# A change to a kernel

A Trainium2 kernel in Tile. Each change is traced through the code before it is run; then its result is given, and at the end why.

## The inputs

From the reference program:

~~~python
D_MODEL = 1024
BATCH = 1
SEQ = 512
DEPTH = 2
CHUNK = 64
Q_BLOCK = 128
EPS = 1e-6
RET_HEADS = 4
RET_DK = 64
RET_DV = 64
RET_THETA = 10000.0
DIFF_HEADS = 4
DIFF_DK = 64
DIFF_DV = 2 * DIFF_DK
ROPE_THETA = 500000.0
ROPE_DIMS = DIFF_DK // 4
GLA_HEADS = 4
GLA_DK = 32
GLA_DV = 64
GLA_RANK = 16
GLA_TAU = 16.0
RET_W = RET_HEADS * RET_DV
DIFF_W = DIFF_HEADS * DIFF_DV
GLA_W = GLA_HEADS * GLA_DV
MIX_WIDTH = RET_W + DIFF_W + GLA_W
IN_SPLITS = (RET_HEADS * RET_DK, RET_HEADS * RET_DK, RET_W, RET_W,
             DIFF_HEADS * 2 * DIFF_DK, DIFF_HEADS * 2 * DIFF_DK, DIFF_W,
             GLA_HEADS * GLA_DK, GLA_HEADS * GLA_DK, GLA_W, GLA_RANK, GLA_W)
IN_WIDTH = sum(IN_SPLITS)
N_EXPERTS = 32
N_GROUPS = 8
EXPERTS_PER_GROUP = N_EXPERTS // N_GROUPS
TOP_K = 2
GROUP_SCORE_K = 2
D_EXPERT = 512
MOE_BLOCK = 256
kernel_name = "hybrid_ret_diff_gla_grouped_moe_adaln"
~~~

The reference program's inputs, by name, type and shape:

~~~text
x: float32 [1, 512, 1024]
c: float32 [1, 1024]
positions: int32 [1, 512]
w_mod: float32 [2, 1024, 6144]
b_mod: float32 [2, 6144]
norm1_g: float32 [2, 1024]
norm2_g: float32 [2, 1024]
w_in: float32 [2, 1024, 3344]
ret_norm_g: float32 [2, 64]
diff_q_g: float32 [2, 64]
diff_k_g: float32 [2, 64]
lam_q1: float32 [2, 64]
lam_k1: float32 [2, 64]
lam_q2: float32 [2, 64]
lam_k2: float32 [2, 64]
diff_sub_g: float32 [2, 128]
gla_w_a2: float32 [2, 16, 128]
gla_b_a: float32 [2, 128]
gla_norm_g: float32 [2, 64]
w_out: float32 [2, 1024, 1024]
router_w: float32 [1024, 32]
router_b: float32 [32]
w_gate: float32 [2, 32, 1024, 512]
w_up: float32 [2, 32, 1024, 512]
w_down: float32 [2, 32, 512, 1024]
~~~

## The kernel

This version passes the check below.

~~~python
import math
from contextlib import ExitStack
import numpy as np
import concourse.bass as bass
import concourse.tile as tile
from concourse.bass import ds
from concourse import mybir
from concourse._compat import with_exitstack
F32 = mybir.dt.float32
F32R = mybir.dt.float32r
I32 = mybir.dt.int32
U8 = mybir.dt.uint8
AF = mybir.ActivationFunctionType
OP = mybir.AluOpType
AX = mybir.AxisListType
ENG = mybir.EngineType
PSUM = bass.MemoryType.PSUM
DEPTH, S, D, NT, KD = 2, 512, 1024, 4, 8
NE, NG, FE = 32, 8, 512
EPS = 1e-6
NEG = -1.0e30
COLS = {"dq": (1024, 512), "dk": (1536, 512), "dv": (2048, 512), "rqk": (0, 512), "rvg": (512, 512),
        "gqkv": (2560, 512), "ga": (3072, 272)}
def _constants():
    c, a = {}, {}
    p = np.arange(128)
    s, t = p[:, None], p[None, :]
    c["ident"] = np.eye(128)
    c["iota"] = np.broadcast_to(np.arange(128.0), (128, 128))
    c["ustrict"] = (s < t)
    c["ones"] = np.ones((128, 128))
    c["gidx"] = np.broadcast_to(8.0 - np.arange(8.0), (128, 8))
    c["eidx"] = np.broadcast_to(32.0 - np.arange(32.0), (128, 32))
    ifr = np.float32(1.0) / (10000.0 ** (np.arange(32) / 32.0)).astype(np.float32)
    ifd = np.float32(1.0) / (500000.0 ** (np.arange(8) / 8.0)).astype(np.float32)
    c["ifreq"] = np.broadcast_to(np.concatenate([ifr, ifd]), (128, 40))
    lg = np.log(1.0 - 2.0 ** (-5.0 - np.arange(4.0)))
    c["rkdec"] = np.exp(lg[None, :] * (127.0 - p[:, None])) * 0.125
    g128 = np.zeros((128, 2))
    q = np.zeros((128, 2, 128))
    for hp in range(2):
        for b in range(2):
            q[b * 64:(b + 1) * 64, hp] = np.exp(lg[2 * hp + b] * (p + 1.0))[None]
            g128[b * 64:(b + 1) * 64, hp] = np.exp(lg[2 * hp + b] * 128.0)
    c["rg128"] = g128
    d = np.exp(lg[:, None, None] * np.abs(t - s)) * ((s // 64) <= (t // 64)) * 0.125
    a["rdec"] = np.stack([np.stack([d[2 * hp + b] for hp in range(2)]) for b in range(2)]).transpose(2, 0, 1, 3)
    a["rqdec"] = q
    w = np.zeros((128, 8, 128))
    for lv in range(7):
        L = 1 << lv
        m = (t // (2 * L)) * 2 * L + L - 1
        w[:, lv] = np.where(t > m, (s > m) & (s <= t), (s > t) & (s <= m))
    w[:, 7] = s <= t
    a["wexp"] = w
    a["wsuf"] = (s > t)
    a["pad"] = np.zeros((128, 128))
    a["dmask"] = np.concatenate([np.zeros((128, 384)), np.where((s < 64) & (t >= 64), NEG, 0.0)], 1)
    def pack(c):
        off, cols, n = {}, [], 0
        for k, v in c.items():
            v = np.ascontiguousarray(np.asarray(v, np.float32).reshape(128, -1))
            off[k] = (n, v.shape[1])
            cols.append(v)
            n += v.shape[1]
        return np.ascontiguousarray(np.concatenate(cols, 1)), off
    masks = [s == t]
    for lv in range(6):
        L = 1 << lv
        masks.append(((s // (2 * L)) == (t // (2 * L))) & ((s // L) != (t // L)))
    masks.append((s < 64) & (t >= 64))
    return pack(c), pack(a), np.ascontiguousarray(np.stack(masks, 1).astype(np.float32).reshape(128, -1))
(CONST, COFF), (CATT, AOFF), MASKS = _constants()
class _Pool:
    count = 0
    def __init__(self, pool):
        self.pool = pool
    def tile(self, shape, dt=F32, tag=None, **kw):
        _Pool.count += 1
        tag = tag or f"u{_Pool.count}"
        return self.pool.tile(shape, dt, tag=tag, name=f"{tag}_{_Pool.count}", **kw)
@with_exitstack
def hybrid_trunk(ctx: ExitStack, tc: tile.TileContext, x, c, positions, w_mod, b_mod, norm1_g, norm2_g, w_in,
                 ret_norm_g, diff_q_g, diff_k_g, lam_q1, lam_k1, lam_q2, lam_k2, diff_sub_g,
                 gla_w_a2, gla_b_a, gla_norm_g, w_out, router_w, router_b, w_gate, w_up, w_down,
                 const, catt, masks, out, dbg=None, depth=DEPTH, ngrp=NG, nslot=17):
    nc = tc.nc
    V, A, G, T, SP = nc.vector, nc.scalar, nc.gpsimd, nc.tensor, nc.sync
    cp = _Pool(ctx.enter_context(tc.tile_pool(name="const", bufs=1)))
    dr = _Pool(ctx.enter_context(tc.tile_pool(name="dram", bufs=1, space=bass.MemoryType.DRAM)))
    big = _Pool(ctx.enter_context(tc.tile_pool(name="big", bufs=nslot)))
    def slot(shape, dt=F32):
        return big.tile(shape, dt, tag="B8")
    def dump(name, ap):
        if dbg and name in dbg:
            SP.dma_start(dbg[name], ap)
    def bcast(src, n, parts=128):
        return bass.AP(tensor=src.tensor, offset=src.offset, ap=[[0, parts], [1, n]])
    def col(src):
        return src.rearrange("(p o) -> p o", o=1)
    K = cp.tile([128, CONST.shape[1]])
    SP.dma_start(K, const)
    X = cp.tile([128, NT, D])
    for i in range(NT):
        SP.dma_start(X[:, i], x[0, i * 128:(i + 1) * 128, :])
    MK = cp.tile([128, 8, 128], U8)
    mf = slot([128, 8, 128])
    A.dma_start(mf, masks.rearrange("p (l t) -> p l t", l=8))
    G.tensor_copy(MK, mf)
    def cst(name):
        o, n = COFF[name]
        return K[:, o:o + n]
    ident = cst("ident")
    one_c = cp.tile([128, 1])
    G.memset(one_c, 1.0)
    ones_r = cp.tile([1, 32])
    G.memset(ones_r, 1.0)
    cc = cp.tile([128, KD])
    A.dma_start(cc, c.rearrange("b (k p) -> p (b k)", p=128))
    posi = cp.tile([128, NT], I32)
    A.dma_start(posi, positions.rearrange("b (i p) -> p (b i)", p=128))
    rw = cp.tile([128, KD, NE])
    A.dma_start(rw, router_w.rearrange("(k p) e -> p k e", p=128))
    rb = cp.tile([128, NE])
    A.dma_start(rb, bcast(router_b, NE))
    gt2b = cp.tile([128, D])
    A.activation(cc, cc, AF.Silu)
    c32 = cp.tile([128, KD, 32])
    V.tensor_copy(c32, cc[:, :, None].to_broadcast([128, KD, 32]))
    RC = cp.tile([128, NT, 40])
    RS = cp.tile([128, NT, 40])
    def rotary_tables(w2):
        posf = w2([128, NT])
        V.tensor_copy(posf, posi)
        ang, k, r, t = [w2([128, NT, 40]) for n in range(4)]
        V.tensor_tensor(ang, posf[:, :, None].to_broadcast([128, NT, 40]),
                        cst("ifreq")[:, None, :].to_broadcast([128, NT, 40]), op=OP.mult)
        c1, c2 = 6.28125, float(np.float32(0.001934051513671875))
        c3 = 2.0 * math.pi - c1 - c2
        magic = 12582912.0
        for dst, ph in ((RS, 0.0), (RC, 0.25)):
            V.tensor_scalar(k, ang, 1.0 / (2.0 * math.pi), ph, op0=OP.mult, op1=OP.add)
            V.tensor_scalar(k, k, magic, None, op0=OP.add)
            V.tensor_scalar(k, k, -magic, None, op0=OP.add)
            V.tensor_scalar(r, k, -c1, None, op0=OP.mult)
            V.tensor_add(r, r, ang)
            for cx in (c2, c3):
                V.tensor_scalar(t, k, -cx, None, op0=OP.mult)
                V.tensor_add(r, r, t)
            if ph:
                V.tensor_scalar(r, r, math.pi / 2.0, None, op0=OP.add)
            V.tensor_scalar(r, r, 3.1415925, -3.1415925, op0=OP.min, op1=OP.max)
            A.activation(dst, r, AF.Sin)
    mods = dr.tile([depth, 6 * D])
    for l in range(depth):
        lam_init = 0.8 - 0.6 * math.exp(-0.3 * l)
        with ExitStack() as ps:
            rt = _Pool(ps.enter_context(tc.tile_pool(name=f"rt{l}", bufs=1)))
            att = ps.enter_context(ExitStack())
            sm = _Pool(att.enter_context(tc.tile_pool(name=f"sm{l}", bufs=1)))
            wk = _Pool(att.enter_context(tc.tile_pool(name=f"wk{l}", bufs=1)))
            pacc = _Pool(att.enter_context(tc.tile_pool(name=f"pacc{l}", bufs=1, space=PSUM)))
            pp = _Pool(att.enter_context(tc.tile_pool(name=f"pp{l}", bufs=1, space=PSUM)))
            ACC = pacc.tile([128, 4, 512])
            def bt():
                return pp.tile([128, 512], tag="t", bufs=2)
            def w4(shape, dt=F32):
                return wk.tile(shape, dt, tag="w4", bufs=4)
            def w2(shape, dt=F32):
                return wk.tile(shape, dt, tag="w2", bufs=8)
            def rsqrt(dst, ms, n):
                t = sm.tile([128, n], tag=f"rs{n}", bufs=2)
                A.activation(t, ms, AF.Ln)
                A.activation(dst, t, AF.Exp, scale=-0.5)
                V.tensor_mul(t, dst, dst)
                V.tensor_mul(t, t, ms)
                V.tensor_scalar(t, t, -0.5, 1.5, op0=OP.mult, op1=OP.add)
                V.tensor_mul(dst, dst, t)
            def mod_group(ml, g):
                br = slot([1, 2048])
                A.dma_start(br, b_mod[ml, g * 2048:(g + 1) * 2048].rearrange("(o n) -> o n", o=1))
                bank = bt()
                for k in range(KD):
                    wm = slot([128, 2048])
                    SP.dma_start(wm, w_mod[ml, k * 128:(k + 1) * 128, g * 2048:(g + 1) * 2048])
                    for j in range(4):
                        T.matmul(bank[32 * j:32 * j + 32, :], c32[:, k, :], wm[:, j * 512:(j + 1) * 512],
                                 start=(k == 0), stop=False)
                for j in range(4):
                    T.matmul(bank[32 * j:32 * j + 32, :], ones_r, br[:, j * 512:(j + 1) * 512], start=False, stop=True)
                mr = w2([128, 512])
                A.copy(mr, bank)
                A.dma_start(mods[ml, g * 2048:(g + 1) * 2048].rearrange("(j f) -> j f", j=4),
                            mr.rearrange("(j r) f -> j r f", j=4)[:, 0])
            if l == 0:
                rotary_tables(w2)
                mod_group(0, 0)
            CA = slot([128, 2048])
            A.dma_start(CA, catt[:, 0:2048])
            CB = slot([128, 2048])
            A.dma_start(CB[:, 0:512], catt[:, 2048:2560])
            gt1b = CB[:, 1024:2048]
            dmask = CB[:, 0:512]
            def catc(name):
                o, n = AOFF[name]
                return CA[:, o:o + n]
            g1 = sm.tile([128, KD])
            A.dma_start(g1, norm1_g[l].rearrange("(k p) -> p k", p=128))
            mgain = sm.tile([128, KD])
            for h in range(2):
                for b in range(2):
                    A.dma_start(mgain[64 * h:64 * h + 64, b:b + 1], col(ret_norm_g[l]))
                    A.dma_start(mgain[64 * h:64 * h + 64, 6 + b:7 + b], col(gla_norm_g[l]))
            dsg = sm.tile([128, 1])
            A.dma_start(dsg, col(diff_sub_g[l]))
            V.tensor_scalar(mgain[:, 2:6], dsg.to_broadcast([128, 4]), 1.0 - lam_init, None, op0=OP.mult)
            qkg = sm.tile([128, 2])
            rg16 = sm.tile([128, 2, 16])
            G.memset(qkg, 1.0)
            for n, gd in enumerate((diff_q_g, diff_k_g)):
                for h in range(2):
                    A.dma_start(qkg[64 * h + 16:64 * h + 64, n:n + 1], col(gd[l, 16:64]))
                A.dma_start(rg16[:, n], bcast(gd[l, 0:16], 16))
            lv = sm.tile([128, 4, 64])
            for n, ld in enumerate((lam_q1, lam_k1, lam_q2, lam_k2)):
                A.dma_start(lv[:, n], bcast(ld[l], 64))
            lt = sm.tile([128, 64])
            ls = sm.tile([128, 2])
            for n in range(2):
                V.tensor_tensor_reduce(out=lt, in0=lv[:, 2 * n], in1=lv[:, 2 * n + 1], scale=1.0, scalar=0.0,
                                       op0=OP.mult, op1=OP.add, accum_out=ls[:, n:n + 1])
            A.activation(ls, ls, AF.Exp)
            lam = sm.tile([128, 1])
            V.tensor_scalar(lam, ls[:, 0:1], ls[:, 1:2], lam_init, op0=OP.subtract, op1=OP.add)
            wa2 = sm.tile([17, 128])
            A.dma_start(wa2[0:16], gla_w_a2[l])
            A.dma_start(wa2[16:17], gla_b_a[l].rearrange("(o n) -> o n", o=1))
            sh1 = sm.tile([128, KD])
            sc1 = sm.tile([128, KD])
            A.dma_start(sh1, mods[l, 0:D].rearrange("(k p) -> p k", p=128))
            A.dma_start(sc1, mods[l, D:2 * D].rearrange("(k p) -> p k", p=128))
            V.scalar_tensor_tensor(sc1, sc1, 1.0, g1, op0=OP.add, op1=OP.mult)
            ss = sm.tile([128, NT])
            for i in range(NT):
                junk = w4([128, D])
                A.activation(junk, X[:, i], AF.Square, accum_out=ss[:, i:i + 1])
            V.tensor_scalar(ss, ss, 1.0 / D, EPS, op0=OP.mult, op1=OP.add)
            rstd = sm.tile([128, NT])
            rsqrt(rstd, ss, NT)
            xn = [slot([128, 2, D]) for _ in range(2)]
            for i in range(NT):
                V.tensor_scalar(xn[i // 2][:, i % 2], X[:, i], rstd[:, i:i + 1], None, op0=OP.mult)
            hhi = [slot([128, 4, 512], F32R) for _ in range(2)]
            hlo = [slot([128, 4, 512], F32R) for _ in range(2)]
            for k in range(KD):
                b = bt()
                for i in range(NT):
                    T.transpose(b[:, i * 128:(i + 1) * 128], xn[i // 2][:, i % 2, k * 128:(k + 1) * 128], ident)
                hf = w2([128, 512])
                V.tensor_scalar(hf, b, sc1[:, k:k + 1], sh1[:, k:k + 1], op0=OP.mult, op1=OP.add)
                A.copy(hhi[k // 4][:, k % 4], hf)
                V.tensor_sub(hlo[k // 4][:, k % 4], hf, hhi[k // 4][:, k % 4])
            def project(src, n, ah, al, done):
                for kh in range(2):
                    raw = slot([128, 4, n])
                    SP.dma_start(raw, src[kh * 512:(kh + 1) * 512].rearrange("(k p) f -> p k f", p=128))
                    for q in range(2):
                        hl = slot([128, 2, 2, n], F32R)
                        hi, lo = hl[:, 0], hl[:, 1]
                        A.copy(hi, raw[:, 2 * q:2 * q + 2])
                        V.tensor_sub(lo, raw[:, 2 * q:2 * q + 2], hi)
                        for i in range(NT):
                            tk = slice(i * 128, (i + 1) * 128)
                            for k in range(2):
                                for n3, (a, w) in enumerate(((ah, hi), (ah, lo), (al, hi))):
                                    T.matmul(ACC[:, i, :n], a[kh][:, 2 * q + k, tk], w[:, k, :],
                                             start=(kh == 0 and q == 0 and k == 0 and n3 == 0),
                                             stop=(kh == 1 and q == 1 and k == 1 and n3 == 2))
                            if kh == 1 and q == 1:
                                done(i, ACC[:, i, :n])
            P = {}
            def in_chunk(name):
                c0, n = COLS[name]
                pt = slot([128, NT, n])
                P[name] = pt
                def done(i, ps_):
                    if i % 2:
                        V.tensor_copy(pt[:, i], ps_)
                    else:
                        A.copy(pt[:, i], ps_)
                project(w_in[l, :, c0:c0 + n], n, hhi, hlo, done)
                dump(f"p_{name}_{l}", pt)
            qkT = {}
            rq = sm.tile([128, NT, 8])
            def diff_prep(n):
                pt = P[("dq", "dk")[n]]
                pf = pt.rearrange("p i n -> p (i n)")
                pg = pf.rearrange("p (g d) -> p g d", d=64)
                sq = slot([128, 2048])
                G.tensor_mul(sq, pf, pf)
                ms = sm.tile([128, NT * 8], tag="dms")
                V.tensor_reduce(ms, sq.rearrange("p (g d) -> p g d", d=64), axis=AX.X, op=OP.add)
                V.tensor_scalar(ms, ms, 1.0 / 64, EPS, op0=OP.mult, op1=OP.add)
                rr = sm.tile([128, NT * 8], tag="drr")
                rsqrt(rr, ms, NT * 8)
                if n == 0:
                    V.tensor_scalar(rq.rearrange("p i g -> p (i g)"), rr, 0.125, None, op0=OP.mult)
                else:
                    V.tensor_tensor(pg, pg, rr[:, :, None].to_broadcast([128, NT * 8, 64]), op=OP.mult)
                xg = w2([128, NT * 8, 16])
                G.tensor_tensor(xg, pg[:, :, 0:16], rg16[:, n][:, None, :].to_broadcast([128, NT * 8, 16]), op=OP.mult)
                tt = w2([128, 2, NT, 8, 8])
                t1, t2 = tt[:, 0], tt[:, 1]
                xv = xg.rearrange("p (i g) d -> p i g d", i=NT)
                pv = pt.rearrange("p i (g d) -> p i g d", d=64)
                cb = RC[:, :, 32:40][:, :, None, :].to_broadcast([128, NT, 8, 8])
                sb = RS[:, :, 32:40][:, :, None, :].to_broadcast([128, NT, 8, 8])
                G.tensor_tensor(t1, xv[:, :, :, 0:8], cb, op=OP.mult)
                G.tensor_tensor(t2, xv[:, :, :, 8:16], sb, op=OP.mult)
                G.tensor_tensor(pv[:, :, :, 0:8], t1, t2, op=OP.subtract)
                G.tensor_tensor(t1, xv[:, :, :, 0:8], sb, op=OP.mult)
                G.tensor_tensor(t2, xv[:, :, :, 8:16], cb, op=OP.mult)
                G.tensor_tensor(pv[:, :, :, 8:16], t1, t2, op=OP.add)
                tT = slot([128, 4, 512])
                for h in range(4):
                    b = bt()
                    for i in range(NT):
                        T.transpose(b[:, i * 128:(i + 1) * 128], pt[:, i, h * 128:(h + 1) * 128], ident)
                    A.activation(tT[:, h], b, AF.Copy, scale=qkg[:, n:n + 1])
                qkT[n] = tT
            def diff_tile(i):
                L = 128 * (i + 1)
                o = pp.tile([128, 512], tag="o", bufs=1)
                for h in range(4):
                    mx = sm.tile([128, 2], tag="mx", bufs=2)
                    nb = sm.tile([128, 2], tag="nb", bufs=2)
                    su = sm.tile([128, 2], tag="su", bufs=2)
                    es = []
                    for cc_ in range(2):
                        s_ps = pp.tile([128, 512], tag="s", bufs=1)
                        r0 = 64 * cc_
                        T.matmul(s_ps[:, :L], qkT[0][r0:r0 + 64, h, i * 128:(i + 1) * 128],
                                 qkT[1][r0:r0 + 64, h, 0:L], start=True, stop=True)
                        e = w2([128, 512])
                        V.tensor_tensor_reduce(out=e[:, :L], in0=s_ps[:, :L], in1=dmask[:, 512 - L:], scale=1.0,
                                               scalar=NEG, op0=OP.add, op1=OP.max, accum_out=mx[:, cc_:cc_ + 1])
                        es.append(e)
                    V.scalar_tensor_tensor(nb, mx, -1.0, rq[:, i, 2 * h:2 * h + 2], op0=OP.mult, op1=OP.mult)
                    for cc_ in range(2):
                        A.activation(es[cc_][:, :L], es[cc_][:, :L], AF.Exp, bias=nb[:, cc_:cc_ + 1],
                                     scale=rq[:, i, 2 * h + cc_:2 * h + cc_ + 1], accum_out=su[:, cc_:cc_ + 1])
                    V.reciprocal(su, su)
                    V.tensor_scalar(es[1][:, :L], es[1][:, :L], su[:, 1:2], lam, op0=OP.mult, op1=OP.mult)
                    V.scalar_tensor_tensor(es[0][:, :L], es[0][:, :L], su[:, 0:1], es[1][:, :L], op0=OP.mult,
                                           op1=OP.subtract)
                    b = bt()
                    for kb in range(i + 1):
                        T.transpose(b[:, kb * 128:(kb + 1) * 128], es[0][:, kb * 128:(kb + 1) * 128], ident)
                    aT = w2([128, 512])
                    A.copy(aT[:, :L], b[:, :L])
                    for kb in range(i + 1):
                        T.matmul(o[:, h * 128:(h + 1) * 128], aT[:, kb * 128:(kb + 1) * 128],
                                 P["dv"][:, kb, h * 128:(h + 1) * 128], start=(kb == 0), stop=(kb == i))
                A.copy(od[:, i], o)
            def ret_prep():
                pt = P["rqk"]
                pv = pt.rearrange("p i (a h d) -> p i (a h) d", a=2, h=4)
                cb = RC[:, :, 0:32][:, :, None, :].to_broadcast([128, NT, 8, 32])
                sb = RS[:, :, 0:32][:, :, None, :].to_broadcast([128, NT, 8, 32])
                rot = slot([128, NT, 512])
                rv_ = rot.rearrange("p i (g d) -> p i g d", d=64)
                ta, tb = w4([128, NT, 8, 32]), w4([128, NT, 8, 32])
                G.tensor_tensor(ta, pv[:, :, :, 0:32], cb, op=OP.mult)
                V.tensor_tensor(tb, pv[:, :, :, 32:64], sb, op=OP.mult)
                V.tensor_tensor(rv_[:, :, :, 0:32], ta, tb, op=OP.subtract)
                ta, tb = w4([128, NT, 8, 32]), w4([128, NT, 8, 32])
                G.tensor_tensor(ta, pv[:, :, :, 0:32], sb, op=OP.mult)
                V.tensor_tensor(tb, pv[:, :, :, 32:64], cb, op=OP.mult)
                V.tensor_tensor(rv_[:, :, :, 32:64], ta, tb, op=OP.add)
                rT = slot([128, 4, 512])
                for blk in range(4):
                    b = bt()
                    for i in range(NT):
                        T.transpose(b[:, i * 128:(i + 1) * 128], rot[:, i, blk * 128:(blk + 1) * 128], ident)
                    A.copy(rT[:, blk], b)
                qk2 = slot([128, 2, 1024])
                qd = qk2[:, 0].rearrange("p (a n) -> p a n", a=2)
                kd = qk2[:, 1].rearrange("p (i n) -> p i n", i=NT)
                G.tensor_tensor(qd.rearrange("p a (i t) -> p a i t", i=NT),
                                rT[:, 0:2].rearrange("p a (i t) -> p a i t", i=NT),
                                catc("rqdec").rearrange("p (a t) -> p a t", a=2)[:, :, None, :].to_broadcast(
                                    [128, 2, NT, 128]), op=OP.mult)
                G.tensor_tensor(kd.rearrange("p i (h d) -> p i h d", h=4),
                                rot[:, :, 256:512].rearrange("p i (h d) -> p i h d", h=4),
                                cst("rkdec")[:, None, :, None].to_broadcast([128, NT, 4, 64]), op=OP.mult)
                st = sm.tile([128, 2, 128], tag="rstate")
                G.memset(st, 0.0)
                return rT, qd, kd, st
            def ret_tile(i, o):
                rT, qd, kd, st = RT
                tsl = slice(i * 128, (i + 1) * 128)
                at = w2([128, 2, 256])
                for hp in range(2):
                    for b in range(2):
                        T.matmul(ACC[:, b, hp * 128:(hp + 1) * 128], rT[64 * b:64 * b + 64, 2 + hp, tsl],
                                 rT[64 * b:64 * b + 64, hp, tsl], start=True, stop=True)
                for b in range(2):
                    V.tensor_tensor(at[:, b], ACC[:, b, 0:256], catc("rdec")[:, b * 256:(b + 1) * 256], op=OP.mult)
                for hp in range(2):
                    if i:
                        T.matmul(o[:, hp * 128:(hp + 1) * 128], qd[:, hp, tsl], st[:, hp, :], start=True, stop=False)
                    for b in range(2):
                        h = 2 * hp + b
                        T.matmul(o[:, h * 64:(h + 1) * 64], at[:, b, hp * 128:(hp + 1) * 128],
                                 P["rvg"][:, i, h * 64:(h + 1) * 64], start=(i == 0), stop=(i == 0 or b == 1))
                if i < NT - 1:
                    kv = pp.tile([128, 512], tag="s", bufs=1)
                    for hp in range(2):
                        T.matmul(kv[:, hp * 128:(hp + 1) * 128], kd[:, i, hp * 128:(hp + 1) * 128],
                                 P["rvg"][:, i, hp * 128:(hp + 1) * 128], start=True, stop=True)
                    for hp in range(2):
                        for b in range(2):
                            r = slice(64 * b, 64 * b + 64)
                            V.scalar_tensor_tensor(st[r, hp, r], st[r, hp, r], cst("rg128")[r, hp:hp + 1],
                                                   kv[r, hp * 128 + 64 * b:hp * 128 + 64 * b + 64],
                                                   op0=OP.mult, op1=OP.add)
            def gla_prep():
                pt = P["gqkv"]
                gaT = w2([32, 512])
                G.memset(gaT, 1.0)
                b = bt()
                for i in range(NT):
                    T.transpose(b[0:16, i * 128:(i + 1) * 128], P["ga"][:, i, 0:16], ident)
                V.tensor_copy(gaT[0:16], b[0:16])
                z = bt()
                for i in range(NT):
                    T.matmul(z[:, i * 128:(i + 1) * 128], gaT[0:17, i * 128:(i + 1) * 128], wa2, start=True, stop=True)
                gx = slot([128, 3, 512])
                la, gT = gx[:, 2].rearrange("p (i d) -> p i d", i=NT), gx[:, 0:2]
                t = w2([128, 512])
                A.activation(t, z, AF.Abs)
                A.activation(t, t, AF.Exp, scale=-1.0)
                A.activation(t, t, AF.Ln, bias=one_c)
                V.tensor_scalar(gx[:, 2], z, 0.0, None, op0=OP.min)
                V.tensor_sub(gx[:, 2], gx[:, 2], t)
                V.tensor_scalar(gx[:, 2], gx[:, 2], 1.0 / 16.0, None, op0=OP.mult)
                for n in range(2):
                    b = bt()
                    for i in range(NT):
                        T.transpose(b[:, i * 128:(i + 1) * 128], pt[:, i, n * 128:(n + 1) * 128], ident)
                    A.activation(gT[:, n], b, AF.Copy, scale=(32.0 ** -0.5 if n == 0 else 1.0))
                st = sm.tile([128, 4, 64], tag="gstate")
                G.memset(st, 0.0)
                return la, gT, st
            def gla_tile(i, o):
                la, gT, st = GT
                tsl = slice(i * 128, (i + 1) * 128)
                F = w4([128, 8, 128])
                Ff = F.rearrange("p a t -> p (a t)")
                for n in range(2):
                    b = bt()
                    T.matmul(b, la[:, i], catc("wexp")[:, n * 512:(n + 1) * 512], start=True, stop=True)
                    A.activation(Ff[:, n * 512:(n + 1) * 512], b, AF.Exp)
                QF, KF = w4([128, 8, 128]), w4([128, 7, 128])
                V.tensor_tensor(QF, F, gT[:, 0, tsl][:, None, :].to_broadcast([128, 8, 128]), op=OP.mult)
                G.tensor_tensor(KF, F[:, 0:7], gT[:, 1, tsl][:, None, :].to_broadcast([128, 7, 128]), op=OP.mult)
                at = w2([128, 4, 128])
                for rnd in range(2):
                    for q in range(4):
                        lvl = rnd * 4 + q
                        for h in range(4):
                            r = slice(32 * h, 32 * h + 32)
                            kk = gT[r, 1, tsl] if lvl == 0 else KF[r, lvl - 1, :]
                            qq = gT[r, 0, tsl] if lvl == 0 else QF[r, lvl - 1, :]
                            T.matmul(ACC[:, h, q * 128:(q + 1) * 128], kk, qq, start=True, stop=True)
                    for q in range(4):
                        lvl = rnd * 4 + q
                        src = ACC[:, :, q * 128:(q + 1) * 128]
                        if lvl == 0:
                            V.tensor_tensor(at, src, ident[:, None, :].to_broadcast([128, 4, 128]), op=OP.mult)
                        else:
                            V.copy_predicated(at, MK[:, lvl, None, :].to_broadcast([128, 4, 128]), src)
                if i:
                    T.matmul(o[:, 256:512], QF[:, 7, :], st.rearrange("p h e -> p (h e)"), start=True, stop=False)
                for h in range(4):
                    T.matmul(o[:, 256 + h * 64:256 + (h + 1) * 64], at[:, h, :],
                             P["gqkv"][:, i, 256 + h * 64:256 + (h + 1) * 64], start=(i == 0),
                             stop=(i == 0 or h == 3))
                if i < NT - 1:
                    b = bt()
                    T.matmul(b[:, 0:128], catc("wsuf"), la[:, i], start=True, stop=True)
                    kx = sm.tile([128, 128], tag="gkx")
                    A.activation(kx, b[:, 0:128], AF.Exp)
                    V.tensor_mul(kx, kx, P["gqkv"][:, i, 128:256])
                    kv = pp.tile([128, 512], tag="s", bufs=1)
                    T.matmul(kv[:, 0:256], kx, P["gqkv"][:, i, 256:512], start=True, stop=True)
                    for h in range(4):
                        r = slice(32 * h, 32 * h + 32)
                        V.scalar_tensor_tensor(st[r, h], st[r, h], F[r, 7, 127:128], kv[r, h * 64:(h + 1) * 64],
                                               op0=OP.mult, op1=OP.add)
            in_chunk("dq")
            diff_prep(0)
            in_chunk("dk")
            diff_prep(1)
            in_chunk("dv")
            od = slot([128, NT, 512])
            diff_tile(0)
            in_chunk("rqk")
            RT = ret_prep()
            diff_tile(1)
            in_chunk("rvg")
            diff_tile(2)
            in_chunk("gqkv")
            diff_tile(3)
            in_chunk("ga")
            GT = gla_prep()
            silus = slot([128, NT, 512])
            A.activation(silus[:, :, 0:256], P["rvg"][:, :, 256:512], AF.Silu)
            A.activation(silus[:, :, 256:512], P["ga"][:, :, 16:272], AF.Silu)
            if l == 0:
                for g in (1, 2):
                    mod_group(0, g)
            A.dma_start(gt1b, bcast(mods[l, 2 * D:3 * D], D))
            A.dma_start(gt2b, bcast(mods[l, 5 * D:6 * D], D))
            m2 = slot([128, 2, D])
            sh2b, m2b = m2[:, 0], m2[:, 1]
            A.dma_start(sh2b, bcast(mods[l, 3 * D:4 * D], D))
            A.dma_start(m2b, bcast(mods[l, 4 * D:5 * D], D))
            g2b = w4([128, D])
            A.dma_start(g2b, bcast(norm2_g[l], D))
            V.scalar_tensor_tensor(m2b, m2b, 1.0, g2b, op0=OP.add, op1=OP.mult)
            mh = [slot([128, 4, 512], F32R) for _ in range(2)]
            ml_ = [slot([128, 4, 512], F32R) for _ in range(2)]
            for i in range(NT):
                o = pp.tile([128, 512], tag="o", bufs=1)
                ret_tile(i, o)
                gla_tile(i, o)
                md = w4([128, D])
                A.copy(md[:, 0:256], o[:, 0:256])
                A.copy(md[:, 768:1024], o[:, 256:512])
                G.tensor_copy(md[:, 256:768], od[:, i])
                dump(f"md_{l}_{i}", md)
                sq = w4([128, D])
                G.tensor_mul(sq, md, md)
                ms = sm.tile([128, 12], tag="oms", bufs=2)
                for c0, n, g0 in ((0, 64, 0), (256, 128, 4), (768, 64, 8)):
                    V.tensor_reduce(ms[:, g0:g0 + 4], sq[:, c0:c0 + 4 * n].rearrange("p (h d) -> p h d", h=4), axis=AX.X,
                                    op=OP.add)
                V.tensor_scalar(ms[:, 4:8], ms[:, 4:8], 0.5, None, op0=OP.mult)
                V.tensor_scalar(ms, ms, 1.0 / 64, EPS, op0=OP.mult, op1=OP.add)
                rr = sm.tile([128, 12], tag="orr", bufs=2)
                rsqrt(rr, ms, 12)
                for c0, n, g0 in ((0, 64, 0), (256, 128, 4), (768, 64, 8)):
                    mv = md[:, c0:c0 + 4 * n].rearrange("p (h d) -> p h d", h=4)
                    V.tensor_tensor(mv, mv, rr[:, g0:g0 + 4, None].to_broadcast([128, 4, n]), op=OP.mult)
                G.tensor_mul(md[:, 0:256], md[:, 0:256], silus[:, i, 0:256])
                G.tensor_mul(md[:, 768:1024], md[:, 768:1024], silus[:, i, 256:512])
                for q in range(2):
                    b = bt()
                    for k in range(4):
                        T.transpose(b[:, k * 128:(k + 1) * 128], md[:, (4 * q + k) * 128:(4 * q + k + 1) * 128], ident)
                    for k in range(4):
                        g_ = mgain[:, 4 * q + k:4 * q + k + 1]
                        d = mh[q][:, k, i * 128:(i + 1) * 128]
                        A.activation(d, b[:, k * 128:(k + 1) * 128], AF.Copy, scale=g_)
                        V.scalar_tensor_tensor(ml_[q][:, k, i * 128:(i + 1) * 128], b[:, k * 128:(k + 1) * 128], g_, d,
                                               op0=OP.mult, op1=OP.subtract)
            for n in range(2):
                cs_ = slice(n * 512, (n + 1) * 512)
                def done(i, ps_):
                    t = w2([128, 512])
                    V.tensor_mul(t, ps_, gt1b[:, cs_])
                    G.tensor_add(X[:, i, cs_], X[:, i, cs_], t)
                project(w_out[l, :, cs_], 512, mh, ml_, done)
            if l == 0 and depth > 1:
                for g in range(3):
                    mod_group(1, g)
            h2h = [slot([128, 2, D], F32R) for _ in range(2)]
            h2l = [slot([128, 2, D], F32R) for _ in range(2)]
            lg = sm.tile([128, NT, NE])
            for i in range(NT):
                dump(f"x1_{l}_{i}", X[:, i])
                s2 = sm.tile([128, 1], tag="s2", bufs=2)
                junk = w4([128, D])
                A.activation(junk, X[:, i], AF.Square, accum_out=s2)
                V.tensor_scalar(s2, s2, 1.0 / D, EPS, op0=OP.mult, op1=OP.add)
                r2 = sm.tile([128, 1], tag="r2", bufs=2)
                rsqrt(r2, s2, 1)
                h2 = w4([128, D])
                V.scalar_tensor_tensor(h2, X[:, i], r2, m2b, op0=OP.mult, op1=OP.mult)
                V.tensor_add(h2, h2, sh2b)
                dump(f"h2_{l}_{i}", h2)
                A.copy(h2h[i // 2][:, i % 2], h2)
                V.tensor_sub(h2l[i // 2][:, i % 2], h2, h2h[i // 2][:, i % 2])
                pl = pp.tile([128, 512], tag="s", bufs=1)
                for q in range(2):
                    b = bt()
                    for k in range(4):
                        T.transpose(b[:, k * 128:(k + 1) * 128], h2[:, (4 * q + k) * 128:(4 * q + k + 1) * 128], ident)
                    hT = w2([128, 4, 128])
                    A.copy(hT.rearrange("p k t -> p (k t)"), b)
                    for k in range(4):
                        T.matmul(pl[:, 0:NE], hT[:, k], rw[:, 4 * q + k], start=(q == 0 and k == 0),
                                 stop=(q == 1 and k == 3))
                V.tensor_copy(lg[:, i], pl[:, 0:NE])
            def rtile(shape=None):
                return sm.tile(shape or [128, NT, NE])
            sc = rtile()
            A.activation(sc, lg, AF.Exp, scale=-1.0)
            V.tensor_scalar(sc, sc, 1.0, None, op0=OP.add)
            V.reciprocal(sc, sc)
            bi = rtile([128, NT, 8, 4])
            bif = bi.rearrange("p i g e -> p i (g e)")
            V.tensor_tensor(bif, sc, rb[:, None, :].to_broadcast([128, NT, NE]), op=OP.add)
            u = [rtile([128, NT, 8]) for n in range(6)]
            V.tensor_tensor(u[0], bi[:, :, :, 0], bi[:, :, :, 1], op=OP.max)
            V.tensor_tensor(u[1], bi[:, :, :, 0], bi[:, :, :, 1], op=OP.min)
            V.tensor_tensor(u[2], bi[:, :, :, 2], bi[:, :, :, 3], op=OP.max)
            V.tensor_tensor(u[3], bi[:, :, :, 2], bi[:, :, :, 3], op=OP.min)
            V.tensor_tensor(u[4], u[0], u[2], op=OP.max)
            V.tensor_tensor(u[5], u[0], u[2], op=OP.min)
            V.tensor_tensor(u[1], u[1], u[3], op=OP.max)
            V.tensor_tensor(u[5], u[5], u[1], op=OP.max)
            V.tensor_add(u[4], u[4], u[5])
            r1 = rtile([128, NT])
            def first_max(dst, vals, idx, n, tmp):
                ib = idx[:, None, :].to_broadcast([128, NT, n])
                V.tensor_reduce(r1, vals, axis=AX.X, op=OP.max)
                V.tensor_tensor(tmp, vals, r1[:, :, None].to_broadcast([128, NT, n]), op=OP.is_equal)
                V.tensor_tensor(tmp, tmp, ib, op=OP.mult)
                V.tensor_reduce(r1, tmp, axis=AX.X, op=OP.max)
                V.tensor_tensor(dst, r1[:, :, None].to_broadcast([128, NT, n]), ib, op=OP.is_equal)
            grp = rtile([128, NT, 8])
            first_max(grp, u[4], cst("gidx"), 8, u[1])
            tmp, oh1, oh2 = rtile(), rtile(), rtile()
            V.tensor_tensor(bi, bi, grp[:, :, :, None].to_broadcast([128, NT, 8, 4]), op=OP.mult)
            V.tensor_scalar(u[0], grp, -NEG, NEG, op0=OP.mult, op1=OP.add)
            V.tensor_tensor(bi, bi, u[0][:, :, :, None].to_broadcast([128, NT, 8, 4]), op=OP.add)
            first_max(oh1, bif, cst("eidx"), NE, tmp)
            V.tensor_scalar(tmp, oh1, NEG, None, op0=OP.mult)
            V.tensor_add(bif, bif, tmp)
            first_max(oh2, bif, cst("eidx"), NE, tmp)
            ws = [rtile([128, NT]) for n in range(3)]
            for n, oh in enumerate((oh1, oh2)):
                V.tensor_mul(tmp, oh, sc)
                V.tensor_reduce(ws[n], tmp, axis=AX.X, op=OP.add)
            V.tensor_add(ws[2], ws[0], ws[1])
            V.reciprocal(ws[2], ws[2])
            gate, spos = rt.tile([128, NT, NE]), rt.tile([128, NT, NG])
            nbi = rt.tile([1, NG + 1], I32)
            for n, oh in enumerate((oh1, oh2)):
                V.tensor_mul(ws[n], ws[n], ws[2])
                V.tensor_tensor(tmp if n else gate, oh, ws[n][:, :, None].to_broadcast([128, NT, NE]), op=OP.mult)
            V.tensor_add(gate, gate, tmp)
            pc = bt()
            for i in range(NT):
                for j in range(i + 1):
                    T.matmul(pc[:, i * NG:(i + 1) * NG], cst("ustrict") if j == i else cst("ones"), grp[:, j],
                             start=(j == 0), stop=(j == i))
            for i in range(NT):
                T.matmul(pc[:, 128:128 + NG], cst("ones"), grp[:, i], start=(i == 0), stop=(i == NT - 1))
            V.scalar_tensor_tensor(spos.rearrange("p i e -> p (i e)"), pc[:, 0:NT * NG], 1.0,
                                   grp.rearrange("p i e -> p (i e)"), op0=OP.add, op1=OP.mult)
            V.tensor_scalar(spos, spos, -1.0, None, op0=OP.add)
            nbf, nbt = rtile([1, NG]), rtile([1, NG])
            V.tensor_scalar(nbf, pc[0:1, 128:128 + NG], 0.5, None, op0=OP.is_gt)
            for j in range(1, NT):
                V.tensor_scalar(nbt, pc[0:1, 128:128 + NG], 128.0 * j + 0.5, None, op0=OP.is_gt)
                V.tensor_add(nbf, nbf, nbt)
            V.tensor_copy(nbi[:, 0:NG], nbf)
            V.tensor_reduce(nbt[:, 0:1], nbf, axis=AX.X, op=OP.max)
            V.tensor_copy(nbi[:, NG:NG + 1], nbt[:, 0:1])
            dump(f"gate_{l}", gate)
            dump(f"spos_{l}", spos)
            dump(f"nb_{l}", nbi)
            att.close()
            wm = _Pool(ps.enter_context(tc.tile_pool(name=f"wm{l}", bufs=2)))
            pm = _Pool(ps.enter_context(tc.tile_pool(name=f"pm{l}", bufs=1, space=PSUM)))
            def pbank(tag, bufs=1, shape=None):
                return pm.tile(shape or [128, 512], tag=tag, bufs=bufs)
            def gather(sp, gx):
                Pt = wm.tile([128, NT, 128], F32R, tag="eP")
                V.tensor_tensor(Pt, cst("iota")[:, None, :].to_broadcast([128, NT, 128]),
                                sp.to_broadcast([128, NT, 128]), op=OP.is_equal)
                xg = wm.tile([128, D], tag="exg", bufs=1)
                for q in range(2):
                    b = pbank("x", 2)
                    for i in range(NT):
                        for n, hh in enumerate((h2h, h2l)):
                            T.matmul(b, Pt[:, i], hh[i // 2][:, i % 2, q * 512:(q + 1) * 512],
                                     start=(i == 0 and n == 0), stop=(i == NT - 1 and n == 1))
                    if q:
                        A.copy(xg[:, q * 512:(q + 1) * 512], b)
                    else:
                        V.tensor_copy(xg[:, q * 512:(q + 1) * 512], b)
                xT = slot([128, 2, KD, 128], F32R)
                for q in range(2):
                    b = pbank("x", 2, [128, 4, 128])
                    for k in range(4):
                        T.transpose(b[:, k], xg[:, (4 * q + k) * 128:(4 * q + k + 1) * 128], ident)
                    A.copy(xT[:, 0, 4 * q:4 * q + 4], b)
                    V.tensor_sub(xT[:, 1, 4 * q:4 * q + 4], b, xT[:, 0, 4 * q:4 * q + 4])
                b = pbank("x", 2, [128, NT, 128])
                for i in range(NT):
                    T.transpose(b[:, i], Pt[:, i].bitcast(F32), ident)
                PT = wm.tile([128, NT, 128], F32R, tag="ePT")
                A.copy(PT, b)
                b = pbank("x", 2)
                for i in range(NT):
                    T.matmul(b[:, 0:4], Pt[:, i].bitcast(F32), gx[:, i], start=(i == 0), stop=(i == NT - 1))
                gc = wm.tile([128, 4], tag="egc")
                V.tensor_copy(gc, b[:, 0:4])
                return xT, PT, gc
            count = [0]
            def split(raw):
                hl = slot([128, 2, 1024], F32R)
                A.copy(hl[:, 0], raw)
                count[0] += 1
                (G if count[0] % 4 == 0 else V).tensor_sub(hl[:, 1], raw, hl[:, 0])
                return hl
            def three(out, a, ka, hl, c0, start, stop):
                for n, (x_, w_) in enumerate(((0, 0), (0, 1), (1, 0))):
                    T.matmul(out, a[:, x_, ka], hl[:, w_, c0:c0 + 512], start=(start and n == 0), stop=(stop and n == 2))
            def expert(e, j, xT, gc, ya):
                ban = []
                for name, wt in (("g", w_gate), ("u", w_up)):
                    acc = pbank(name)
                    ban.append(acc)
                    for q in range(2):
                        raw = slot([128, 4, FE])
                        SP.dma_start(raw, wt[l, ds(e, 1), q * 512:(q + 1) * 512, :].rearrange(
                            "o (k p) f -> p (o k) f", p=128))
                        for r in range(2):
                            hl = split(raw[:, 2 * r:2 * r + 2].rearrange("p k f -> p (k f)"))
                            for k in range(2):
                                kk = 4 * q + 2 * r + k
                                three(acc, xT, kk, hl, k * 512, kk == 0, kk == KD - 1)
                s = wm.tile([128, FE], tag="es", bufs=1)
                A.activation(s, ban[0], AF.Silu)
                u_ = wm.tile([128, FE], tag="eu", bufs=1)
                V.scalar_tensor_tensor(u_, ban[1], gc[:, j:j + 1], s, op0=OP.mult, op1=OP.mult)
                b = pbank("ut", 1, [128, 4, 128])
                for q in range(4):
                    T.transpose(b[:, q], u_[:, q * 128:(q + 1) * 128], ident)
                uT = wm.tile([128, 2, 4, 128], F32R, tag="euT", bufs=1)
                A.copy(uT[:, 0], b)
                V.tensor_sub(uT[:, 1], b, uT[:, 0])
                for q in range(2):
                    raw = slot([128, 2, D])
                    SP.dma_start(raw, w_down[l, ds(e, 1), q * 256:(q + 1) * 256, :].rearrange(
                        "o (k p) f -> p (o k) f", p=128))
                    for r in range(2):
                        hl = split(raw[:, r])
                        for n in range(2):
                            three(ya[:, n], uT, 2 * q + r, hl, n * 512, j == 0 and q == 0 and r == 0,
                                  j == 3 and q == 1 and r == 1)
            def combine(PT, ya, eng):
                yh = slot([128, 2, 2, 512], F32R)
                A.copy(yh[:, 0], ya)
                V.tensor_sub(yh[:, 1], ya, yh[:, 0])
                for i in range(NT):
                    for n in range(2):
                        cs_ = slice(n * 512, (n + 1) * 512)
                        b = pbank("x", 2)
                        for m in range(2):
                            T.matmul(b, PT[:, i], yh[:, m, n], start=(m == 0), stop=(m == 1))
                        t = wm.tile([128, 512], tag="ect")
                        V.tensor_mul(t, b, gt2b[:, cs_])
                        eng.tensor_add(X[:, i, cs_], X[:, i, cs_], t)
            for g in range(ngrp):
                xT, PT, gc = gather(spos[:, :, g:g + 1], gate[:, :, 4 * g:4 * g + 4])
                ya = pbank("y", 1, [128, 2, 512])
                for j in range(4):
                    expert(4 * g + j, j, xT, gc, ya)
                combine(PT, ya, G)
            bound = "a count of at most 512 tokens in blocks of 128"
            nov = nc.values_load(nbi[0:1, NG:NG + 1], min_val=0, max_val=4, skip_runtime_bounds_check_because=bound)
            with tc.If(nov > 1):
                with tc.For_i(0, NG, 1) as g:
                    nb = nc.values_load(nbi[0:1, ds(g, 1)], min_val=0, max_val=4,
                                        skip_runtime_bounds_check_because=bound)
                    with tc.If(nb > 1):
                        sp = wm.tile([128, NT, 1], tag="espx")
                        gx = wm.tile([128, NT, 4], tag="egx")
                        V.tensor_copy(sp, spos[:, :, ds(g, 1)])
                        V.tensor_copy(gx, gate[:, :, ds(g * 4, 4)])
                        with tc.For_i(1, nb, 1):
                            V.tensor_scalar(sp, sp, -128.0, None, op0=OP.add)
                            xT, PT, gc = gather(sp, gx)
                            ya = pbank("y", 1, [128, 2, 512])
                            for j in range(4):
                                expert(g * 4 + j, j, xT, gc, ya)
                            combine(PT, ya, V)
            dump(f"xo_{l}", X)
    for i in range(NT):
        SP.dma_start(out[0, i * 128:(i + 1) * 128, :], X[:, i])
_INS = ["x", "c", "positions", "w_mod", "b_mod", "norm1_g", "norm2_g", "w_in", "ret_norm_g", "diff_q_g", "diff_k_g",
        "lam_q1", "lam_k1", "lam_q2", "lam_k2", "diff_sub_g", "gla_w_a2", "gla_b_a", "gla_norm_g", "w_out",
        "router_w", "router_b", "w_gate", "w_up", "w_down"]
_OUTS = [((1, S, D), "float32")]
def kernel(**inputs):
    import concourse.bacc as _bacc
    import concourse.tile as _tile
    from concourse import mybir as _mybir
    from concourse.bass_utils import run_bass_kernel_spmd as _run
    nc = _bacc.Bacc("TRN2", target_bir_lowering=False, num_devices=1)
    given = [(n, np.ascontiguousarray(inputs[n])) for n in _INS] + [("const", CONST), ("catt", CATT), ("masks", MASKS)]
    arrays, args = {}, []
    for name, a in given:
        arrays[f"in_{name}_dram"] = a
        args.append(nc.dram_tensor(f"in_{name}_dram", a.shape, _mybir.dt.from_np(a.dtype), kind="ExternalInput").ap())
    for i, (shape, dtype) in enumerate(_OUTS):
        dt = _mybir.dt.from_np(np.dtype(dtype))
        args.append(nc.dram_tensor(f"out_{i}_dram", shape, dt, kind="ExternalOutput").ap())
    with _tile.TileContext(nc) as tc:
        hybrid_trunk(tc, *args)
    r = _run(nc, [arrays], core_ids=[0])
    return r.results[0]["out_0_dram"]
~~~

## The check

Each version is built for the chip and then run in the instruction-level simulator with its race detector on. The run must end, and the outputs must be finite and agree with the reference within bounds. A version can fail by a data race, a semaphore race, a deadlock, NaN or inf, wrong values, a read of memory that it has not written, or a refusal by the build. The simulator fills memory that was never written with NaN and refuses most reads of bytes that still belong to an earlier tile. Tile gives a tile its slot at its first write; tiles of one tag take their slots in the order in which the code first writes them, while other ready work may be reordered; a deadlock over slots is found when the kernel is built.

## Change 1, to the kernel above

~~~diff
--- before.py
+++ after.py
@@ -83,7 +83,7 @@
 def hybrid_trunk(ctx: ExitStack, tc: tile.TileContext, x, c, positions, w_mod, b_mod, norm1_g, norm2_g, w_in,
                  ret_norm_g, diff_q_g, diff_k_g, lam_q1, lam_k1, lam_q2, lam_k2, diff_sub_g,
                  gla_w_a2, gla_b_a, gla_norm_g, w_out, router_w, router_b, w_gate, w_up, w_down,
-                 const, catt, masks, out, dbg=None, depth=DEPTH, ngrp=NG, nslot=17):
+                 const, catt, masks, out, dbg=None, depth=DEPTH, ngrp=NG, nslot=13, nhl=4):
     nc = tc.nc
     V, A, G, T, SP = nc.vector, nc.scalar, nc.gpsimd, nc.tensor, nc.sync
     cp = _Pool(ctx.enter_context(tc.tile_pool(name="const", bufs=1)))
@@ -91,6 +91,8 @@
     big = _Pool(ctx.enter_context(tc.tile_pool(name="big", bufs=nslot)))
     def slot(shape, dt=F32):
         return big.tile(shape, dt, tag="B8")
+    def piece(shape):
+        return big.tile(shape, F32R, tag="H8", bufs=nhl)
     def dump(name, ap):
         if dbg and name in dbg:
             SP.dma_start(dbg[name], ap)
@@ -265,7 +267,7 @@
                     raw = slot([128, 4, n])
                     SP.dma_start(raw, src[kh * 512:(kh + 1) * 512].rearrange("(k p) f -> p k f", p=128))
                     for q in range(2):
-                        hl = slot([128, 2, 2, n], F32R)
+                        hl = piece([128, 2, 2, n])
                         hi, lo = hl[:, 0], hl[:, 1]
                         A.copy(hi, raw[:, 2 * q:2 * q + 2])
                         V.tensor_sub(lo, raw[:, 2 * q:2 * q + 2], hi)
@@ -713,7 +715,7 @@
                 return xT, PT, gc
             count = [0]
             def split(raw):
-                hl = slot([128, 2, 1024], F32R)
+                hl = piece([128, 2, 1024])
                 A.copy(hl[:, 0], raw)
                 count[0] += 1
                 (G if count[0] % 4 == 0 else V).tensor_sub(hl[:, 1], raw, hl[:, 0])
~~~

### Trace

1. The diff, in order.
   - Signature: `nslot=17` becomes `nslot=13`, and `nhl=4` is added. This touches the SBUF pool "big", tag B8.
   - New helper `piece`: pool "big", tag H8, `bufs=nhl`, dtype F32R.
   - `project`: `hl` `[128, 2, 2, n]` moves from B8 to H8.
   - `split`: `hl` `[128, 2, 1024]` moves from B8 to H8.
   - PSUM tags, engines, operands and indices stay as they were.

2. Space. A B8 tile is 2048 fp32 values, 8192 bytes per partition. H8 has the same maximum (2·2·512 or 2·1024). 13·8192 + 4·8192 = 139264 bytes equals 17·8192, so the pool does not grow.

3. H8 contents. Does each piece have a writer before its first read? `A.copy(hi, ...)` and `V.tensor_sub(lo, ...)` write both halves before the matmuls; in `split`, `A.copy(hl[:, 0], raw)` and the `tensor_sub` do the same. The matmuls that free a piece write `ACC` or an expert bank and need no later piece. For n=272 the tile is smaller than its slot. H8 turns over freely.

4. B8 through the first chunks. Long-lived tiles are CA, CB, `hhi` (2) and `hlo` (2): 6. `xn` dies at the transposes. dq leaves `qkT[0]` (7), dk leaves `qkT[1]` (8), dv stays (9), `od` is written in `diff_tile(0)` (10). `ret_prep` then holds `rot`, `rT`, `qk2` with rqk already dead: exactly 13. After `rot` dies 12 remain, and rvg makes 13.

5. Does `in_chunk("gqkv")` stop, since its `raw` would be a 14th tile? The live set is CA, CB, hhi 2, hlo 2, qkT 2, dv, od, rT, qk2, rvg. `diff_tile(3)` comes later in the code but first-writes no B8 tile; its tags are s, o, t, w2 and small sm tags, none of which `project` uses. As ready work it can go ahead and free both qkT tiles and dv. The live set falls to 10, and the gqkv raw gets a slot. No cycle here.

6. Up to the mixing loop. gqkv makes 11 and ga 12; the last projection then frees the four hhi/hlo tiles, leaving 8. `gx` makes 9, `silus` 10, and ga's last read leaves 9. `mod_group` needs `br` and a rotating `wm`: 11 at least, which fits.

7. The mixing loop by hand. `m2` is filled by DMA: 10. At i=0, q=0, `mh[0]` gets its first write (11) and `ml_[0]` (12). At q=1 `mh[1]` is 13. Then `V.scalar_tensor_tensor(ml_[q]...` first-writes `ml_[1]`: 14. Live names: CA, CB, od, rT, qk2, rvg, gqkv, gx, silus, m2, mh 2, ml_ 2. Only 13 slots exist.

8. Can one of those die before `ml_[1]` is written? CA's `wexp`, gx, gqkv, rvg, `rT`, `qd` in qk2, `od[:, i]` and `silus[:, i]` are all read at i=3. CB holds `gt1b`, read by the w_out `done`; `m2` holds `sh2b` and `m2b`, read after it; `mh` and `ml_` are read by w_out. So a slot can only come from running trip 3 ahead.

9. Can trips 1 to 3 run ahead, as `diff_tile(3)` did? The blocked instruction reads `b`, a tile of tag "t" with `bufs=2`, so one t bank stays held. Trip 1 can use the other bank for its two wexp products, the wsuf product and its q=0 transposes. Its q=1 bank also feeds a write of `ml_[1]`, so it is held too. At i=2 `gla_tile` needs `b = bt()` before `F`: neither t bank is free. `F` of trip 2 precedes all later w4 tiles, so md of trip 3 cannot pass it. `ACC` is one tile, and trip 3's matmuls into it follow trip 2's GLA reads of it. Trip 3 cannot complete, nothing releases, and the cycle closes: `ml_[1]` waits on trip 3, trip 3 on a t bank, the t bank on `ml_[1]`.

10. The expert phase. h2h 2, h2l 2, xT, yh and a few raw tiles stay below 13, and `split` takes H8. No second fault.

11. Weighing. The space is unchanged and the earlier squeeze at gqkv opens by reordering, but the mixing loop needs 14 B8 tiles at once and moving `hl` out did not lower that number. The shortage does not depend on the schedule. The forecast is a deadlock over slots, reported at build time, in layer 0.

Verdict before the run: it deadlocks (chance of passing: 4 in 100).

### Result

The version deadlocked.

~~~text
DeadlockException: Deadlock detected!
Tile B8_345_1875 (needed by I-2006, InstTensorScalarPtr from kernel.py::568) is waiting for a slot of tag 'B8' of pool 'big' (bufs=13); all of that tag's slots are held by B8_120_792, B8_170_1011, B8_175_1036, B8_214_1139, B8_258_1362, B8_312_1723, B8_317_1745, B8_33_197, B8_340_1866, B8_342_1872, B8_343_1873, B8_344_1874, B8_34_199.
Tile o_403_2293 (needed by I-2301, InstMatmult from kernel.py::413) is waiting for a slot of tag 'o' of pool 'pp0' (bufs=1); all of that tag's slots are held by o_384_2153.
Tile t_388_2175 (needed by I-2176, InstMatmult from kernel.py::464) is waiting for a slot of tag 't' of pool 'pp0' (bufs=2); all of that tag's slots are held by t_364_2000, t_383_2140.
If the tiles on a line above must be live at the same time, raise bufs= for their tag or give some of them another tag.
  line 817, in kernel: with _tile.TileContext(nc) as tc:
~~~

## Trying a fix

Steps 7 and 9 found this fault. B8_345_1875 is the first write of `ml_[1]`, the fourteenth tile; t_388_2175 and o_403_2293 wait behind it. The fault is `nslot=13, nhl=4`; this repair supplies 14 B8 slots without enlarging the pool.

~~~diff
--- before.py
+++ after.py
@@ -84,5 +84,5 @@
                  ret_norm_g, diff_q_g, diff_k_g, lam_q1, lam_k1, lam_q2, lam_k2, diff_sub_g,
                  gla_w_a2, gla_b_a, gla_norm_g, w_out, router_w, router_b, w_gate, w_up, w_down,
-                 const, catt, masks, out, dbg=None, depth=DEPTH, ngrp=NG, nslot=13, nhl=4):
+                 const, catt, masks, out, dbg=None, depth=DEPTH, ngrp=NG, nslot=14, nhl=3):
     nc = tc.nc
     V, A, G, T, SP = nc.vector, nc.scalar, nc.gpsimd, nc.tensor, nc.sync
~~~

Fourteen B8 slots hold the ten tiles live before the mixing loop and the four `mh` and `ml_` tiles. The gqkv chunk also peaks at 14, once its first `raw` is freed. The total stays 14 + 3 = 17 slots, 139264 bytes. The new risk is H8 at three, but each piece is freed by matmuls that need no later piece, so even one would turn over. An undetected B8 peak is unlikely. Chance of passing: 94 in 100.

The patched version passed the check.

The run confirms that 14 B8 slots and three H8 slots carry the whole program; it was not run on a chip. The patch cures the fault for the check and keeps the two tags apart at 17 slots in all. It gives up one H8 buffer, so fewer split pieces can be live together. Sending `split` or `project` back to `slot` is no repair by itself: the pieces are not among the fourteen tiles of the mixing loop, so `nslot` would still have to rise.

## Why change 1 failed

A slot stays held until the last reader of its tile. Every B8 tile that the mixing loop holds is read in its last trip or later, so with 13 slots `ml_[1]` can get one only if trip 3's reads run before its first write. They cannot: the q=1 transposes of trips 0 and 1 hold both t banks (`t_364_2000` and `t_383_2140`) until `ml_[1]` is written, trip 2 waits for a t bank, and trip 3 waits for the o bank that trip 2 holds. With that way closed, the loop needs a slot for each of its 14 live tiles. In the first kernel `nslot=17` covered the same loop.

On a chip. The build stops while the instructions are being ordered, so no program exists and nothing reaches a chip.

The trace in hindsight. The forecast was right, and steps 7 and 9 decided it. Step 9 argued trip 3's block through w4 and `ACC`; the message also shows it stopped at tag o, which step 9 did not mention. The doubt of step 5 is settled: no line of the message shows the build stuck at gqkv, and tiles first written after it hold slots. Step 10, on the expert phase, was not reached by the failing build; the patched version ran that phase with 14 B8 and three H8 slots and passed.

To carry over. When a change splits one slot pool into two tags, recount the peak of live tiles left on the old tag, because an unchanged byte total does not show it. For a tile first written inside an unrolled loop, check whether its slot can come free only from a later trip, and which small tags, such as a two-bank PSUM tag, stop that trip from running ahead.
